# A change to a kernel

A Trainium2 kernel in raw Bass. Each change is traced through the code before it is run; then its result is given, and at the end why.

## The inputs

From the reference program:

~~~python
D_MODEL = 1024
BATCH = 1
SEQ = 1024
DEPTH = 1
HEAD_DIM = 64
SWA_Q_HEADS = 8
SWA_KV_HEADS = 2
SWA_GROUP = SWA_Q_HEADS // SWA_KV_HEADS
WINDOW = 128
SWA_BLOCK = 128
DIFF_HEADS = 4
DIFF_QBLOCK = 128
ROPE_THETA = 10000.0
N_EXPERTS = 32
TOP_K = 4
D_FF = D_MODEL
SWIGLU_LIMIT = 7.0
SWIGLU_ALPHA = 1.702
MOE_BLOCK = 128
RMS_EPS = 1e-5
SWA_Q_W = SWA_Q_HEADS * HEAD_DIM
SWA_KV_W = SWA_KV_HEADS * HEAD_DIM
DIFF_QK_W = DIFF_HEADS * 2 * HEAD_DIM
DIFF_V_W = DIFF_HEADS * 2 * HEAD_DIM
IN_SPLITS = (SWA_Q_W, SWA_KV_W, SWA_KV_W, DIFF_QK_W, DIFF_QK_W, DIFF_V_W, D_MODEL, D_MODEL)
IN_WIDTH = sum(IN_SPLITS)
kernel_name = "hybrid_swa_sink_diffattn_gated_moe"
_drawn_inputs = setup_inputs
def setup_inputs(seed: int = 0) -> dict:
    key = jax.random.key(seed)
    ks = jax.random.split(key, 22)
    n = lambda k, shape, s: jax.random.normal(k, shape, jnp.float32) * s
    L, D, E, F = DEPTH, D_MODEL, N_EXPERTS, D_FF
    return {
        "x": n(ks[0], (BATCH, SEQ, D), 1.0),
        "attn_norm_g": 1.0 + n(ks[1], (L, D), 0.01),
        "w_in": n(ks[2], (L, D, IN_WIDTH), D ** -0.5),
        "b_in": n(ks[3], (L, IN_WIDTH), 0.02),
        "swa_sinks": n(ks[4], (L, SWA_Q_HEADS), 0.5),
        "diff_lambda_q1": n(ks[5], (L, HEAD_DIM), 0.1),
        "diff_lambda_k1": n(ks[6], (L, HEAD_DIM), 0.1),
        "diff_lambda_q2": n(ks[7], (L, HEAD_DIM), 0.1),
        "diff_lambda_k2": n(ks[8], (L, HEAD_DIM), 0.1),
        "diff_subln_g": 1.0 + n(ks[9], (L, 2 * HEAD_DIM), 0.01),
        "w_swa_out": n(ks[10], (L, SWA_Q_W, D), SWA_Q_W ** -0.5),
        "w_diff_out": n(ks[11], (L, DIFF_V_W, D), DIFF_V_W ** -0.5),
        "w_o": n(ks[12], (L, D, D), D ** -0.5),
        "ffn_norm_g": 1.0 + n(ks[13], (L, D), 0.01),
        "router_w": n(ks[14], (L, D, E), D ** -0.5),
        "router_b": n(ks[15], (L, E), 0.01),
        "w1": n(ks[16], (L, E, D, 2 * F), D ** -0.5),
        "b1": n(ks[17], (L, E, 2 * F), 0.01),
        "w2": n(ks[18], (L, E, F, D), F ** -0.5),
        "b2": n(ks[19], (L, E, D), 0.01),
        "final_norm_g": 1.0 + n(ks[20], (D,), 0.01),
    }
def setup_inputs(seed=0):
    import zlib
    import numpy as np
    out = dict(_drawn_inputs(seed))
    spreads = {}
    factors = {'swa_sinks': 7.391,
     'diff_lambda_q1': 29.08,
     'diff_subln_g': 7.894,
     'b1': 8.0,
     'b2': 46.537,
     'final_norm_g': 200.0,
     'ffn_norm_g': 2.922,
     'router_b': 8.872}
    for name, (base, spread) in spreads.items():
        noise = np.random.default_rng([zlib.crc32(name.encode()), seed]).standard_normal(out[name].shape)
        drawn = base * np.exp(spread * noise) if base else spread * noise
        out[name] = __import__('jax').numpy.asarray(drawn.astype(out[name].dtype))
    for name, factor in factors.items():
        out[name] = (out[name] * factor).astype(out[name].dtype)
    return out
~~~

## The kernel

This version passes the check below. Parts that the changes do not touch are left out, as marked.

~~~python
import numpy as np
from contextlib import ExitStack
import concourse.bass as bass
from concourse import mybir
F32 = mybir.dt.float32
BF16 = mybir.dt.bfloat16
I32 = mybir.dt.int32
U32 = mybir.dt.uint32
ALU = mybir.AluOpType
ACT = mybir.ActivationFunctionType
AX = mybir.AxisListType
P = 128
D = 1024
S = 1024
NT = S // P
KD = D // P
# ... lines 17 to 19 left out
NEXP, TOPK = 32, 4
FF = 1024
# ... lines 22 to 27 left out
CHUNKS = [(C_QA, 512), (C_KA, 256), (C_QB, 512), (C_KB, 512), (C_VB, 512)]
# ... lines 29 to 33 left out
def shape_constants():
    q, k = np.arange(P)[:, None], np.arange(P)[None, :]
    ident = np.eye(P, dtype=np.float32)
    causal = np.where(k <= q, 0.0, NEG).astype(np.float32)
    before = np.where(k > q, 0.0, NEG).astype(np.float32)
# ... lines 39 to 53 left out
SLABS = [(d, 0) for d in range(AHEAD)] + [(d, 1) for d in range(AHEAD)] + [(d, br) for d in range(AHEAD, KD) for br in range(2)]
SLOT_OF = [(n + 2, 1) if n < 2 else (n, 2) if n < 4 else (n % 4, n // 4 + 2 * (n % 4 // 2)) for n in range(len(SLABS))]
# ... lines 56 to 63 left out
    return [i - 1, i] if i else [0]
# ... lines 65 to 76 stand in the diff
    ctx = ExitStack()
    with ctx:
        def sb(name, shape, dt=F32):
            return ctx.enter_context(nc.sbuf_tensor(name, shape, dt))
        def sem(name):
            return ctx.enter_context(nc.semaphore(name))
        pair = [ctx.enter_context(nc.psum_tensor(f"pair{i}", [P, 1024], F32)) for i in range(2)]
        bank = [pair[i // 2][:, 512 * (i % 2):512 * (i % 2 + 1)] for i in range(4)]
        bank += [ctx.enter_context(nc.psum_tensor(f"bank{i}", [P, 512], F32))[:, :] for i in range(4, 8)]
        ident, causal, band = tabs_s[:, 0:P], tabs_s[:, 2 * P:3 * P], tabs_s[:, P:3 * P]
        small = sb("small", [P, 256])
        eps_c = small[:, 0:1]
# ... lines 89 to 98 left out
        lamv = sb("lamv", [P, 4 * HD])
        early = sb("early", [P, D + NCAT + 2 * NT * HD])
        g1_b = early[:, 0:D]
# ... lines 102 to 118 stand in the diff
        vb = reg_kv[:, 4096:8192].rearrange("p (t e) -> p t e", t=NT)
        wo_s = reg_kv.rearrange("p (k n) -> p k n", k=KD)
        wch = [reg_w[:, i * 4096:(i + 1) * 4096] for i in range(2)]
        obn = reg_w[:, 4096:8192].rearrange("p (t j e) -> p t j e", t=NT, j=4)
        mixT = reg_w.rearrange("p (k n) -> p k n", k=KD)
# ... lines 124 to 133 left out
        ring = [reg_ka[:, 0:1024], reg_ka[:, 1024:2048], reg_g[:, 0:1024], reg_g[:, 1024:2048]]
# ... lines 135 to 137 left out
        sg = [[early[:, (2 * b + c) * 512:(2 * b + c + 1) * 512] for c in range(2)] for b in range(2)]
# ... lines 139 to 167 left out
        def _(sp):
# ... lines 169 to 172 left out
            def load_chunk(c):
                at, n = CHUNKS[c]
# ... lines 175 to 198 left out
            def load_gate(n):
                d, br = SLABS[n]
                slot, _ = SLOT_OF[n]
# ... lines 202 to 240 left out
        def _(act):
# ... lines 242 to 272 left out
            def exps(u):
                kind, i, j = UNITS[u]
                n = len(keys_of(UNITS[u])) * P
                for c in range(2):
# ... lines 277 to 280 left out
                    if kind == "swa":
                        for h in range(4):
                            at = 4 * c + h
# ... lines 284 to 506 left out
        def _(pe):
# ... lines 508 to 621 left out
            def fill(at, n):
                for x in range(at, at + n):
                    g, k = divmod(x, KD)
                    d, half = divmod(g, 2)
                    slot, use = SLOT_OF[d]
# ... lines 627 to 634 left out
            def gates(m):
                d, half = m // 2, m % 2
                for br in gates_of(m):
                    slot, use = SLOT_OF[SLABS.index((d, br))]
# ... lines 639 to 684 left out
QB = 32
NG = P // QB
NPAD = 168
NBLOCKS = S * TOPK // QB + NEXP
PAIRS = NBLOCKS // 2
ROWS = S + QB
DG = D // NG
FG = FF // NG
TABROWS = NEXP * S + 6 * QB
W1P, W2P = 8, 4
# ... lines 695 to 709 stand in the diff
    n = np.zeros((P, 65), np.int32)
    pay = n[:, 0:64].reshape(P, NT, TOPK, 2)
    pay[:, :, :, 0] = NG * (P * np.arange(NT)[None, :, None] + p[:, None, None])
# ... lines 713 to 722 stand in the diff
    ident = tabs_s[:, 0:P]
    xn_d = nc.dram_tensor("xn_rows", [ROWS, D], F32, kind="Internal").ap()
    acc_d = nc.dram_tensor("acc_rows", [ROWS, D], F32, kind="Internal").ap()
# ... lines 726 to 728 left out
    with ExitStack() as ctx:
        def sb(name, shape, dt=F32):
            return ctx.enter_context(nc.sbuf_tensor(name, shape, dt))
# ... lines 732 to 804 stand in the diff
        o_proj, x2_done, bias_split = sem("o_proj"), sem("x2_done"), sem("bias_split")
# ... lines 806 to 813 stand in the diff
        idx_in, xg_in = [sem("idx_in0"), sem("idx_in1")], [sem("xg_in0"), sem("xg_in1")]
        idxg_ready, idxs_ready = sem("idxg_ready"), sem("idxs_ready")
# ... lines 816 to 823 stand in the diff
        w1_d = a["w1"][0].rearrange("e (k p) n -> e k p n", p=P)
        w2_d = a["w2"][0].rearrange("e (h k p) n -> e h p k n", p=P, k=2)
        fin_d = a["out"][0].rearrange("(t p) n -> t p n", p=P)
# ... lines 827 to 838 stand in the diff
                sp.dma_start(b2_all[32 * r:32 * r + 32, :], a["b2"][0]).then_inc(bias_in, 16)
            sp.dma_start(g2_b, a["ffn_norm_g"][0].partition_broadcast(P)).then_inc(route_in, 16)
# ... lines 841 to 850 stand in the diff
            sp.dma_start(xn_d[S:ROWS, :], junk[0:QB, :]).then_inc(zero_out, 16)
            sp.dma_start(acc_d[S:ROWS, :], junk[0:QB, :]).then_inc(zero_out, 16)
            for t in range(NT):
                sp.wait_ge(x2_done, 2 * (t + 1))
                sp.dma_start(acc_d[t * P:(t + 1) * P, :], x2[:, t, :]).then_inc(acc_out, 16)
                sp.wait_ge(xn_ready, t + 1)
                sp.dma_start(xn_d[t * P:(t + 1) * P, :], xn[t % 2]).then_inc(xn_out[t % 2], 16)
                if t == 3:
                    sp.wait_ge(bias_split, 1)
                    for q in range(W1P // 2, W1P):
# ... lines 861 to 896 stand in the diff
            for t in range(NT):
                sp.dma_start(fin[t], acc_d[t * P:(t + 1) * P, :]).then_inc(f_in[t], 16)
            for t in range(NT):
# ... lines 900 to 909 stand in the diff
                for k in range(TOPK):
                    at = t * TOPK + k
                    pool.indirect_dma_start(out=tab_d, out_offset=bass.IndirectOffsetOnAxis(ap=posi[:, at:at + 1].bitcast(U32), axis=0),
                                            in_=pay[:, t, k, :], in_offset=None).then_inc(tab_out, 16)
# ... lines 914 to 922 left out
            def scatter(n, b):
                pool.wait_ge(y_taken, n + 3)
                pool.wait_ge(rows_added, n * 16 + 32)
                pool.tensor_tensor(idxs[b][:, :], idxa[:, bass.ds(n, 1), 0], group, ALU.add).then_inc(idxs_ready, 1)
                pool.wait_ge(idxs_ready, n + 1)
                pool.sem_inc(scatter_go, 1)
                pool.indirect_dma_start(out=acc_parts, out_offset=bass.IndirectOffsetOnAxis(ap=idxs[b][:, :].bitcast(U32), axis=0),
                                        in_=yrow[b], in_offset=None, compute_op=ALU.add).then_inc(rows_added, 16)
            for n in range(2):
                pool.dma_start(spare[:, 8 + n:9 + n], fcs[0:1, n:n + 1]).then_inc(rows_added, 16)
            pool.wait_ge(zero_out, 32)
            pool.wait_ge(acc_out, 16 * NT)
            for n in range(2):
                pool.wait_ge(xn_out[n], 16 * NT // 2)
# ... lines 937 to 939 left out
            n_iters = block_iters(pool)
# ... lines 941 to 950 left out
        def _(act):
# ... lines 952 to 981 left out
            def sigmoid(n):
                act.wait_ge(gate_min, n + 1)
                act.activation(sg, gl, ACT.Sigmoid, scale=SWIGLU_ALPHA).then_inc(sig_ready, 1)
            def weigh_y(n, b):
# ... lines 986 to 994 stand in the diff
            load_slots(3, 1, 1)
# ... lines 996 to 1013 left out
        def _(dve):
# ... lines 1015 to 1028 left out
            def residual(t, half):
                if half == 0:
                    dve.wait_ge(x_back[t], 16)
                v = x2[:, t, half * 512:(half + 1) * 512]
                dve.wait_ge(o_proj, 2 * t + half + 1)
                dve.tensor_tensor(v, v, bank[2 + half][:, :], ALU.add).then_inc(x2_done, 1)
# ... lines 1035 to 1041 stand in the diff
                if t >= 2:
                    dve.wait_ge(xn_turned, 2 * (t - 1))
                    dve.wait_ge(xn_out[t % 2], 16 * (t // 2))
# ... lines 1045 to 1055 left out
            def best(t):
# ... lines 1057 to 1069 left out
                with nc.allow_low_precision(reason="counts of 0 and 1"):
# ... lines 1071 to 1077 stand in the diff
                dve.tensor_tensor(placed[:, :, :], hot[t % 2][:, :, :], row_of[:, :].unsqueeze(1).to_broadcast([P, TOPK, NEXP]), ALU.mult)
                dve.tensor_scalar(pay_f[:, t, :, 1], ex[:, t, :], rexs[:, t:t + 1], None, ALU.mult)
# ... lines 1080 to 1086 left out
            for t in range(NT + 2):
# ... lines 1088 to 1099 left out
                if t == 1:
# ... lines 1101 to 1133 stand in the diff
            def choose(n, b):
                dve.tensor_scalar(sel[b][:, :], e_all[:, bass.ds(n, 1)].to_broadcast([96, QB]), part_e[0:96, :], None, ALU.is_equal).then_inc(sel_ready, 1)
            def swiglu(n, b):
                dve.wait_ge(up_done, n + 1)
                dve.tensor_scalar(gl, up_bank[b][:, 0:FG], SWIGLU_LIMIT, None, ALU.min).then_inc(gate_min, 1)
                dve.tensor_scalar(ul, up_bank[b][:, FG:2 * FG], SWIGLU_LIMIT, -SWIGLU_LIMIT, ALU.min, ALU.max).then_inc(up_taken, 1)
                dve.drain()
# ... lines 1141 to 1157 stand in the diff
                    dve.wait_ge(up_done, n - 1)
                dve.transpose(xT[b], xg[b]).then_inc(xT_ready, 1)
            turn_x(0, 0, 0)
            choose(0, 0)
# ... lines 1162 to 1175 stand in the diff
                        choose(n + 1, m)
# ... lines 1177 to 1184 left out
        def _(pe):
# ... lines 1186 to 1230 left out
            pe.wait_ge(x2_done, 2 * NT)
# ... lines 1232 to 1253 stand in the diff
                pe.wait_ge(sel_ready, n + 1)
                for c in range(NG):
                    pe.matmul(up_bank[b][QB * c:QB * c + QB, :].rearrange("p (h k q) -> p h k q", h=2, q=QB), sel[b][:, :],
                              b1p[:, :].rearrange("p (h k j q) -> p j h k q", h=2, j=NG, q=QB)[:, c], start=False, stop=False)
            def down(n, b, loaded):
# ... lines 1259 to 1261 left out
                pe.wait_ge(act_ready, n + 1)
                for k in range(KD):
                    if k % 2 == 0:
# ... lines 1265 to 1276 stand in the diff
            up(0, 0, 16, range(4, 8))
            with pe.Fori(0, PAIRS) as i:
# ... lines 1279 to 1292 stand in the diff
_INS = ["x", "attn_norm_g", "w_in", "b_in", "swa_sinks", "diff_lambda_q1", "diff_lambda_k1", "diff_lambda_q2", "diff_lambda_k2",
        "diff_subln_g", "w_swa_out", "w_diff_out", "w_o", "ffn_norm_g", "router_w", "router_b", "w1", "b1", "w2", "b2", "final_norm_g"]
# ... lines 1295 to 1301 stand in the diff
        arrays[f"in_{name}"] = v
# ... lines 1303 to 1307 left out
~~~

## The check

Each version is built for the chip and then run in the instruction-level simulator with its race detector on. The run must end, and the outputs must be finite and agree with the reference within bounds. A version can fail by a data race, a semaphore race, a deadlock, NaN or inf, wrong values, a read of memory that it has not written, or a refusal by the build. The simulator fills memory that was never written with NaN and refuses most reads of bytes that still belong to an earlier tile. The race detector takes semaphore waits and drains, with what follows from them, as order. Queue order serves between TensorE's matmuls and transposes, except in the row-tile case below; on another engine it does not order a compute instruction's write after an earlier compute instruction's read, whatever the distance. It also counts as data races, when nothing orders them, two engines on one PSUM bank and 32-partition quadrant, reads included; two matmuls from different row tiles of one tiling mode into one bank and quadrant; and two Pool instructions in which different Q7 cores both read or both write the same 16 partitions, the cores being counted from each operand's start partition. A wait on an engine's compute instruction covers its earlier compute instructions. Most reads of SBUF or PSUM bytes last written under another tensor's name are refused, padding included.

## Change 1, to the kernel above

~~~diff
--- before.py
+++ after.py
@@ -65,12 +65,13 @@
 def program(nc, a):
     with ExitStack() as kept:
         tabs_s = kept.enter_context(nc.sbuf_tensor("tabs_s", [P, 3 * P], F32))
-        reg_h = kept.enter_context(nc.sbuf_tensor("reg_h", [P, 8192], F32))
-        reg_r = kept.enter_context(nc.sbuf_tensor("reg_r", [P, 3 * 8192], F32))
+        big = kept.enter_context(nc.sbuf_tensor("big", [P, 6 * 8192], F32))
         x_back = [kept.enter_context(nc.semaphore(f"x_back{t}")) for t in range(NT)]
-        attention_half(nc, a, tabs_s, reg_h, reg_r, x_back)
-        expert_half(nc, a, tabs_s, reg_h, reg_r, x_back)
-def attention_half(nc, a, tabs_s, reg_h, reg_r, x_back):
+        attention_half(nc, a, tabs_s, big, x_back)
+        expert_half(nc, a, tabs_s, big, x_back)
+def region(big, r):
+    return big[:, r * 8192:(r + 1) * 8192]
+def attention_half(nc, a, tabs_s, big, x_back):
     tabs, rope = shape_constants()
     tabs_d = nc.inline_tensor(tabs, name="masks_table").ap()
     rope_d = nc.inline_tensor(rope, name="rope_table").ap()
@@ -102,17 +103,13 @@
         bias_b = early[:, D:D + NCAT]
         cos_s = early[:, D + NCAT:D + NCAT + NT * HD].rearrange("p (t d) -> p t d", t=NT)
         sin_s = early[:, D + NCAT + NT * HD:].rearrange("p (t d) -> p t d", t=NT)
-        reg_qa = sb("reg_qa", [P, 4096])
-        reg_qb = sb("reg_qb", [P, 4096])
-        reg_ka = sb("reg_ka", [P, 2048])
-        reg_p = reg_r[:, 0:8192]
-        reg_w = reg_r[:, 8192:16384]
-        reg_kv = reg_r[:, 16384:]
-        reg_g = sb("reg_g", [P, 2048])
-        hT = reg_h[:, :].rearrange("p (k n) -> p k n", k=KD)
-        x2 = reg_h[:, :].rearrange("p (t n) -> p t n", t=NT)
-        qaT = reg_qa[:, :].rearrange("p (j n) -> p j n", j=4)
-        qbT = reg_qb[:, :].rearrange("p (j n) -> p j n", j=4)
+        reg_p, reg_w, reg_kv, reg_h = region(big, 0), region(big, 1), region(big, 3), region(big, 4)
+        reg_qa, reg_qb = region(big, 2)[:, 0:4096], region(big, 2)[:, 4096:8192]
+        reg_ka, reg_g = region(big, 5)[:, 0:2048], region(big, 5)[:, 2048:4096]
+        hT = reg_h.rearrange("p (k n) -> p k n", k=KD)
+        x2 = reg_h.rearrange("p (t n) -> p t n", t=NT)
+        qaT = reg_qa.rearrange("p (j n) -> p j n", j=4)
+        qbT = reg_qb.rearrange("p (j n) -> p j n", j=4)
         kaT = reg_ka[:, 0:1024]
         va = reg_ka[:, 1024:2048].rearrange("p (t e) -> p t e", t=NT)
         kbT = reg_kv[:, 0:4096].rearrange("p (j n) -> p j n", j=4)
@@ -695,15 +692,27 @@
 SWIGLU_LIMIT, SWIGLU_ALPHA = 7.0, 1.702
 def expert_constants():
     p = np.arange(P)
-    f = np.zeros((P, 640), np.float32)
+    f = np.zeros((P, 480), np.float32)
     f[:, 0:32] = np.arange(32)[None, :]
     f[:, 32:64] = 32 * np.arange(32)[None, :]
     f[:, 64:96] = S * np.arange(32)[None, :]
-    f[:, 96:96 + NPAD] = np.arange(NPAD)[None, :]
-    f[:, 264:264 + 32] = (p[:, None] <= np.arange(32)[None, :])
-    f[:, 296] = p % 32
-    f[:, 304:304 + NPAD] = QB * np.arange(NPAD)[None, :]
-    f[:, 480:608] = 1.0
+    f[:, 96:128] = (p[:, None] <= np.arange(32)[None, :])
+    f[:, 128:224] = 1.0
+    f[:, 224:256] = (p[:, None] == np.arange(32)[None, :] + 1)
+    f[:, 256] = p % 32
+    first, last = p == 0, p == NEXP - 1
+    f[:, 257] = np.where(first | last, 0, 32)
+    f[:, 258] = np.where(first, 4096, np.where(last, -1, p))
+    f[:, 259] = np.where(last, 999, -1)
+    f[:, 260] = ~last
+    f[:, 261] = np.where(last, 1, 2)
+    f[:, 262] = p + 1
+    f[:, 263] = p
+    n = np.arange(NPAD)
+    q = np.zeros((32, 4, NPAD), np.float32)
+    q[:, 0], q[:, 1] = n % 2, -(n % 2)
+    q[:, 2] = np.where(n % 2, -1 - n // 2, n // 2)
+    q[:, 3] = np.where(n % 2, -1, n)
     b = np.zeros((P, 257), np.float32)
     b[:, 0:128] = (p[:, None] < p[None, :])
     b[:, 128:257] = 1.0
@@ -713,10 +722,11 @@
     n[:, 64] = p // QB
     tab = np.zeros((TABROWS, 2), np.int32)
     tab[:, 0] = NG * (S + np.arange(TABROWS) % QB)
-    return f, b, n, tab
-def expert_half(nc, a, tabs_s, reg_h, reg_r, x_back):
-    fc, bc, ic, tab0 = expert_constants()
+    return f, q.reshape(32, 4 * NPAD), b, n, tab
+def expert_half(nc, a, tabs_s, big, x_back):
+    fc, qc, bc, ic, tab0 = expert_constants()
     fc_d = nc.inline_tensor(fc, name="count_table").ap()
+    qc_d = nc.inline_tensor(qc, name="turn_table").ap()
     bc_d = nc.inline_tensor(bc, name="order_table").ap()
     ic_d = nc.inline_tensor(ic, name="token_table").ap()
     tab0_d = nc.inline_tensor(tab0, name="unused_slots").ap()
@@ -732,73 +742,88 @@
         def sem(name):
             return ctx.enter_context(nc.semaphore(name))
         bank = [ctx.enter_context(nc.psum_tensor(f"xbank{i}", [P, 512], F32)) for i in range(8)]
-        x2 = reg_h[:, :].rearrange("p (t n) -> p t n", t=NT)
-        mixT = reg_r[:, 8192:16384].rearrange("p (k n) -> p k n", k=KD)
-        wo_s = reg_r[:, 16384:].rearrange("p (k n) -> p k n", k=KD)
-        w1_hi = sb("w1_hi", [P, 8192])
-        w1_half = [reg_r[:, 0:8192].rearrange("p (k n) -> p k n", k=4), w1_hi[:, :].rearrange("p (k n) -> p k n", k=4)]
-        w1k = [w1_half[k // 4][:, k % 4, :] for k in range(KD)]
-        w2r = reg_r[:, 8192:16384].rearrange("p (k n) -> p k n", k=KD)
-        next_lo = reg_r[:, 16384:].rearrange("p (k n) -> p k n", k=4)
-        lo_from = reg_r[:, :].rearrange("p (s k n) -> p s k n", s=3, k=4)
-        w2q = [w2r[:, 2 * q:2 * q + 2, :] for q in range(W2P)]
-        stage = sb("stage", [P, 6 * D])
+        x2 = region(big, 4).rearrange("p (t n) -> p t n", t=NT)
+        mixT = region(big, 1).rearrange("p (k n) -> p k n", k=KD)
+        wo_s = region(big, 3).rearrange("p (k n) -> p k n", k=KD)
+        slots = big[:, :].rearrange("p (s r k n) -> p s r k n", s=2, r=3, k=4)
+        w1k = [[slots[:, b, 0 if k < 4 else 2, k % 4, :] for k in range(KD)] for b in range(2)]
+        w2q = [[slots[:, b, 1, q, :].rearrange("p (k n) -> p k n", k=2) for q in range(4)] for b in range(2)]
+        w2r = [region(big, 3 * b + 1).rearrange("p (k n) -> p k n", k=KD) for b in range(2)]
+        stage, routing = region(big, 5)[:, 0:6 * D], region(big, 5)[:, 6 * D:]
         xn = [stage[:, 0:D], stage[:, D:2 * D]]
         xnT = [stage[:, (2 + n) * D:(3 + n) * D].rearrange("p (k s) -> p k s", k=KD) for n in range(2)]
         g2_b, junk = stage[:, 4 * D:5 * D], stage[:, 5 * D:6 * D]
-        b1_all, b2_all = w1_hi[0:96, 0:2 * FF], w1_hi[0:96, 2 * FF:2 * FF + D]
-        b1_left, b2_left = w1_hi[0:96, 4 * D:6 * D], w1_hi[0:96, 6 * D:7 * D]
+        lists = stage[0:96, 4 * D:6 * D]
+        b1_all, b2_all = region(big, 2)[0:96, 0:2 * FF], region(big, 2)[0:96, 2 * FF:2 * FF + D]
+        b1_left, b2_left = region(big, 2)[0:96, 4 * D:6 * D], region(big, 2)[0:96, 6 * D:7 * D]
+        taken = [0]
+        def rt(n, rows=P):
+            at = taken[0]
+            taken[0] += n
+            assert taken[0] <= 2 * D
+            return routing[0:rows, at:at + n]
         b1p = sb("b1p", [96, 2 * FF], BF16)
         b2p = sb("b2p", [96, D], BF16)
-        fcs = sb("fcs", [P, 640])
-        bcs = sb("bcs", [P, 257], BF16)
+        fcs = rt(480)
+        bcs = rt(130).bitcast(BF16)[:, 0:257]
         tok = sb("tok", [P, 65], I32)
         pay = tok[:, 0:64].rearrange("p (t k v) -> p t k v", t=NT, k=TOPK)
         pay_f = tok[:, 0:64].bitcast(F32).rearrange("p (t k v) -> p t k v", t=NT, k=TOPK)
         group = tok[:, 64:65]
-        posi = sb("posi", [P, NT * TOPK], I32)
+        posi = rt(NT * TOPK).bitcast(I32)
         idxa = sb("idxa", [P, NPAD, 2], I32)
         gate_a = idxa[:, :, :].bitcast(F32)
         e_all = sb("e_all", [96, NPAD])
-        listf = sb("listf", [P, 4, NPAD])
-        listi = sb("listi", [P, 4, NPAD], I32)
+        listi = sb("listi", [1, 2, NPAD], I32)
+        events = sb("events", [1, 3, NEXP], I32)
         iters_i = sb("iters_i", [P, 1], I32)
-        rw = sb("rw", [P, KD * NEXP])
-        rw_v = rw[:, :].rearrange("p (k e) -> p k e", k=KD)
-        rb_b = sb("rb_b", [P, NEXP])
-        sm = sb("sm", [P, 256])
-        lg = [sb(f"lg{n}", [P, NEXP]) for n in range(2)]
-        hot = [sb(f"hot{n}", [P, TOPK, NEXP]) for n in range(2)]
-        placed = sb("placed", [P, TOPK, NEXP])
-        row_of = sb("row_of", [P, NEXP])
-        maskb = sb("maskb", [P, NT, NEXP], BF16)
-        over = sb("over", [32, 32])
-        past = sb("past", [32, NPAD])
-        xg = [stage[:, n * DG:(n + 1) * DG] for n in range(2)]
-        xT = [stage[:, D + n * DG:D + (n + 1) * DG] for n in range(2)]
-        gl, ul, sg = (stage[:, 2 * D + n * FG:2 * D + (n + 1) * FG] for n in range(3))
-        act_s = stage[:, 3 * D:3 * D + FG]
-        actT = [stage[:, 3 * D + (n + 1) * FG:3 * D + (n + 2) * FG] for n in range(2)]
-        yrow = [stage[:, 4 * D + n * DG:4 * D + (n + 1) * DG] for n in range(2)]
+        rw_v = rt(KD * NEXP).rearrange("p (k e) -> p k e", k=KD)
+        rb_b = rt(NEXP)
+        sm = rt(232)
+        sm3 = sb("sm3", [P, 32])
+        lg = [rt(NEXP) for n in range(2)]
+        hot = [rt(TOPK * NEXP).rearrange("p (k e) -> p k e", k=TOPK) for n in range(2)]
+        placed = rt(TOPK * NEXP).rearrange("p (k e) -> p k e", k=TOPK)
+        row_of = rt(NEXP)
+        maskb = rt(NT * NEXP // 2).bitcast(BF16).rearrange("p (t e) -> p t e", t=NT)
+        l32 = lists[0:32, :]
+        past, turn_q, hot_p = l32[:, 0:NPAD], l32[:, 168:168 + NPAD], l32[:, 336:336 + NPAD]
+        over, diag_k, diag_t, more, perm, event_of = (l32[:, 512 + 32 * n:544 + 32 * n] for n in range(6))
+        step_e = l32[:, 704:800]
+        l_cols = l32[:, 800:864]
+        row_f, dummy_f = lists[0:1, 1024:1024 + NPAD], lists[0:1, 1200:1200 + NPAD]
+        over_n = lists[0:1, 1400:1402]
+        loop_s = sb("loop_s", [P, 11 * DG])
+        part = [loop_s[:, n * DG:(n + 1) * DG] for n in range(11)]
+        xg, xT, actT, yrow = part[0:2], part[2:4], part[4:6], part[6:8]
+        gl, ul, sg = part[8:11]
+        part_e = sb("part_e", [P, 1])
         sel = [sb(f"sel{n}", [96, QB], BF16) for n in range(2)]
         idxg = [sb(f"idxg{n}", [P, 1], I32) for n in range(2)]
         idxs = [sb(f"idxs{n}", [P, 1], I32) for n in range(2)]
         spare = sb("spare", [1, 16])
         iota_e, iota_32e, iota_se = fcs[:, 0:32], fcs[:, 32:64], fcs[:, 64:96]
-        iota_n, upto = fcs[:, 96:96 + NPAD], fcs[:, 264:296]
-        part_e, iota_qn, ones_f = fcs[:, 296:297], fcs[:, 304:304 + NPAD], fcs[:, 480:608]
+        upto, ones_f, follow = fcs[0:32, 96:128], fcs[0:32, 128:224], fcs[0:32, 224:256]
+        part_c = fcs[:, 256:257]
+        key_mul, key_add, time_add, load_mul, load_add, next_c, expert_c = (fcs[0:32, 257 + n:258 + n] for n in range(7))
+        turn_c = loop_s[0:32, 8 * DG:8 * DG + 4 * NPAD]
+        odd_n, not_odd_n, back_n, even_n = (turn_c[:, n * NPAD:(n + 1) * NPAD] for n in range(4))
         tri, ones_b, one_b = bcs[:, 0:P], bcs[:, P:2 * P], bcs[:, 256:257]
-        eps_c = sm[:, 0:1]
+        eps_c = sm3[:, 0:1]
         ss2, rms2, rstd2 = sm[:, 8:16], sm[:, 16:24], sm[:, 24:32]
         top = sm[:, 32:96].rearrange("p (t k) -> p t k", t=NT)
         topi = sm[:, 96:160].bitcast(U32).rearrange("p (t k) -> p t k", t=NT)
         ex = sm[:, 160:192].rearrange("p (t k) -> p t k", t=NT)
         topf = [sm[:, 192 + 4 * n:196 + 4 * n] for n in range(2)]
         posf = sm[:, 200:204]
-        nb, end_c, count = sm[0:32, 204:205], sm[0:32, 205:206], sm[0:32, 206:207]
+        count, key, rank_c, row_c, span_c, in_a, t_a, t_b, t_c, gap_c, late_c, load_c, n_less = (l_cols[:, n:n + 1] for n in range(13))
+        nb, nb_e = l_cols[:, 16:17], l_cols[:, 16:18]
+        nb_p, ex_p, np_e = l_cols[:, 20:21], l_cols[:, 21:22], l_cols[:, 20:22]
+        end_c, n_c, ex_next, ends = l_cols[:, 24:25], l_cols[:, 25:26], l_cols[:, 26:27], l_cols[:, 24:27]
+        thr_c, load_e, slot_c = l_cols[:, 28:29], l_cols[:, 29:30], l_cols[:, 30:31]
         root_c = sm[:, 207:208]
         ntop, exs, rexs = sm[:, 208:216], sm[:, 216:224], sm[:, 224:232]
-        ss3, rms3, rstd3 = sm[:, 232:240], sm[:, 240:248], sm[:, 248:256]
+        ss3, rms3, rstd3 = sm3[:, 8:16], sm3[:, 16:24], sm3[:, 24:32]
         const_in, route_in, bias_in = sem("const_in"), sem("route_in"), sem("bias_in")
         setup, order_in, tab_in, zero_out = sem("setup"), sem("order_in"), sem("tab_in"), sem("zero_out")
         xn_out, acc_out = [sem("xn_out0"), sem("xn_out1")], sem("acc_out")
@@ -806,8 +831,10 @@
         rms2_ready, xn_ready, xn_turned, xnT_act, xnT_dve = (sem(n) for n in ("rms2_ready", "xn_ready", "xn_turned", "xnT_act", "xnT_dve"))
         logits_done, top_ready, ex_ready, mask_ready = (sem(n) for n in ("logits_done", "top_ready", "ex_ready", "mask_ready"))
         rank_done, rank_taken, place_ready, tab_out = (sem(n) for n in ("rank_done", "rank_taken", "place_ready", "tab_out"))
-        count_done, nb_ready, end_done, past_ready, blocks_done, list_ready = (
-            sem(n) for n in ("count_done", "nb_ready", "end_done", "past_ready", "blocks_done", "list_ready"))
+        count_done, key_ready, key_done, perm_ready, perm_done, nb_ready, end_done, past_ready, blocks_done = (
+            sem(n) for n in ("count_done", "key_ready", "key_done", "perm_ready", "perm_done", "nb_ready", "end_done", "past_ready", "blocks_done"))
+        time_ready, time_done, event_ready, event_done, rows_ready, list_ready = (
+            sem(n) for n in ("time_ready", "time_done", "event_ready", "event_done", "rows_ready", "list_ready"))
         w1_in, w1_used = [sem(f"w1_in{q}") for q in range(W1P)], [sem(f"w1_used{q}") for q in range(W1P)]
         w2_in, w2_used = [sem(f"w2_in{q}") for q in range(W2P)], [sem(f"w2_used{q}") for q in range(W2P)]
         up_done, y_done = w1_used[W1P - 1], w2_used[W2P - 1]
@@ -816,8 +843,7 @@
         xT_ready = sem("xT_ready")
         gate_min, up_taken, sig_ready, act_ready, sel_ready = (sem(n) for n in ("gate_min", "up_taken", "sig_ready", "act_ready", "sel_ready"))
         y_taken, rows_added = sem("y_taken"), sem("rows_added")
-        gather_go, scatter_go, refill_go = sem("gather_go"), sem("scatter_go"), sem("refill_go")
-        w1_filled = [sem(f"w1_filled{k}") for k in range(4)]
+        gather_go, scatter_go = sem("gather_go"), sem("scatter_go")
         f_g, f_in, f_rms, f_ready, f_out = sem("f_g"), [sem(f"f_in{t}") for t in range(NT)], sem("f_rms"), sem("f_ready"), sem("f_out")
         fin = [x2[:, t, :] for t in range(NT)]
         fin_g, fin_junk = stage[:, 4 * D:5 * D], stage[:, 5 * D:6 * D]
@@ -827,12 +853,13 @@
         up_bank, y_bank = [bank[0], bank[1]], [bank[4], bank[5]]
         N_ROUTE = (KD + 2) * 16
         def block_iters(eng):
-            eng.wait_ge(list_ready, 1)
+            eng.wait_ge(rows_ready, 1)
             return eng.value_load(iters_i[0:1, 0:1], min_val=NEXP // 2, max_val=PAIRS)
         block = ctx.enter_context(nc.Block())
         @block.sync
         def _(sp):
-            sp.dma_start(fcs[:, :], fc_d).then_inc(const_in, 16)
+            sp.dma_start(fcs, fc_d).then_inc(const_in, 16)
+            sp.dma_start(turn_c, qc_d).then_inc(const_in, 16)
             sp.dma_start(tok[:, :], ic_d).then_inc(const_in, 16)
             for r in range(3):
                 sp.dma_start(b1_all[32 * r:32 * r + 32, :], a["b1"][0]).then_inc(bias_in, 16)
@@ -841,10 +868,10 @@
             rw_d = a["router_w"][0].rearrange("(m b j q) e -> j m b q e", m=2, j=NG, q=QB)
             for k in range(KD):
                 sp.dma_start(rw_v[:, k, :], rw_d[k // 2, k % 2]).then_inc(route_in, 16)
-            sp.dma_start(rb_b[:, :], a["router_b"][0].partition_broadcast(P)).then_inc(route_in, 16)
+            sp.dma_start(rb_b, a["router_b"][0].partition_broadcast(P)).then_inc(route_in, 16)
             sp.dma_start(tab_d, tab0_d).then_inc(tab_in, 16)
             def first_w1(q):
-                sp.dma_start(w1k[q], w1_d[0, q]).then_inc(w1_in[q], 16)
+                sp.dma_start(w1k[0][q], w1_d[0, q]).then_inc(w1_in[q], 16)
             for q in range(W1P // 2):
                 first_w1(q)
             sp.wait_ge(setup, 2)
@@ -861,36 +888,38 @@
                         first_w1(q)
             sp.wait_ge(o_proj, 2 * NT)
             for q in range(W2P):
-                sp.dma_start(w2q[q], w2_d[0, q]).then_inc(w2_in[q], 16)
+                sp.dma_start(w2q[0][q], w2_d[0, q]).then_inc(w2_in[q], 16)
+            def load_last(k):
+                sp.wait_ge(w1_in[k], 16)
+                sp.dma_start(w1k[1][k], w1_d[NEXP - 1, k]).then_inc(w1_in[k], 16)
             for k in range(4):
-                sp.wait_ge(w1_in[k], 16)
-                sp.dma_start(next_lo[:, k, :], w1_d[1, k]).then_inc(w1_in[k], 16)
+                load_last(k)
+            sp.wait_ge(acc_out, 16 * NT)
+            sp.wait_ge(rms2_ready, NT)
+            sp.wait_ge(xn_ready, NT)
+            for q in range(W2P):
+                sp.wait_ge(w2_in[q], 16)
+                sp.dma_start(w2q[1][q], w2_d[NEXP - 1, q]).then_inc(w2_in[q], 16)
+            sp.wait_ge(tab_out, 16 * NT * TOPK)
+            for n in range(2):
+                sp.wait_ge(xn_out[n], 16 * NT // 2)
             sp.wait_ge(list_ready, 1)
-            def load_hi(i, ended):
-                for k in range(4, KD):
-                    sp.wait_ge(w1_used[k], ended)
-                    sp.dma_start(w1k[k], w1_d[bass.ds(i + 1, 1), k].rearrange("o p n -> (o p) n")).then_inc(w1_in[k], 16)
-            def load_w2(i, ended):
+            for k in range(4, KD):
+                load_last(k)
+            with sp.Fori(0, NEXP - 1) as j:
+                freed = sp.value_load(events[0:1, 0, bass.ds(j, 1)], min_val=1, max_val=NBLOCKS + 1)
+                e = sp.value_load(events[0:1, 1, bass.ds(j, 1)], min_val=0, max_val=NEXP - 1)
+                slot = sp.value_load(events[0:1, 2, bass.ds(j, 1)], min_val=0, max_val=1)
+                for k in range(KD):
+                    sp.wait_ge(w1_used[k], freed)
+                    sp.wait_ge(w1_in[k], j * 16 + 32)
+                    sp.dma_start(slots[:, bass.ds(slot, 1), 0 if k < 4 else 2, k % 4, :].rearrange("p o n -> p (o n)"),
+                                 w1_d[bass.ds(e, 1), k].rearrange("o p n -> (o p) n")).then_inc(w1_in[k], 16)
                 for q in range(W2P):
-                    sp.wait_ge(w2_used[q], ended)
-                    sp.dma_start(w2q[q], w2_d[bass.ds(i + 1, 1), q].rearrange("o p k n -> (o p) k n")).then_inc(w2_in[q], 16)
-            def load_next_lo(i, ended, k):
-                sp.wait_ge(w1_filled[k], ended)
-                sp.dma_start(next_lo[:, k, :], w1_d[bass.ds(i + 2, 1), k].rearrange("o p n -> (o p) n")).then_inc(w1_in[k], 16)
-            with sp.Fori(0, NEXP - 2) as i:
-                ended = sp.value_load(listi[0:1, 2, bass.ds(i, 1)], min_val=1, max_val=NBLOCKS)
-                load_hi(i, ended)
-                load_next_lo(i, ended, 0)
-                load_w2(i, ended)
-                for k in range(1, 4):
-                    load_next_lo(i, ended, k)
-            ended = sp.value_load(listi[0:1, 2, NEXP - 2:NEXP - 1], min_val=1, max_val=NBLOCKS)
-            for k in range(4, KD):
-                sp.wait_ge(w1_used[k], ended)
-                sp.dma_start(w1k[k], w1_d[NEXP - 1, k]).then_inc(w1_in[k], 16)
-            for q in range(W2P):
-                sp.wait_ge(w2_used[q], ended)
-                sp.dma_start(w2q[q], w2_d[NEXP - 1, q]).then_inc(w2_in[q], 16)
+                    sp.wait_ge(w2_used[q], freed)
+                    sp.wait_ge(w2_in[q], j * 16 + 32)
+                    sp.dma_start(slots[:, bass.ds(slot, 1), 1, q, :].rearrange("p o n -> p (o n)").rearrange("p (k n) -> p k n", k=2),
+                                 w2_d[bass.ds(e, 1), q].rearrange("o p k n -> (o p) k n")).then_inc(w2_in[q], 16)
             n_iters = block_iters(sp)
             sp.wait_ge(rows_added, n_iters * 32 + 48)
             sp.dma_start(fin_g, a["final_norm_g"].partition_broadcast(P)).then_inc(f_g, 16)
@@ -900,10 +929,14 @@
                 sp.wait_ge(f_ready, t + 1)
                 sp.dma_start(fin_d[t], fin[t]).then_inc(f_out, 16)
             sp.wait_ge(f_out, 16 * NT)
+            for k in range(KD):
+                sp.wait_ge(w1_in[k], 16 * (NEXP + 1))
+            for q in range(W2P):
+                sp.wait_ge(w2_in[q], 16 * (NEXP + 1))
         @block.gpsimd
         def _(pool):
-            pool.dma_start(bcs[:, :], bc_d).then_inc(order_in, 16)
-            pool.wait_ge(const_in, 32)
+            pool.dma_start(bcs, bc_d).then_inc(order_in, 16)
+            pool.wait_ge(const_in, 48)
             pool.wait_ge(tab_in, 16)
             for t in range(NT):
                 pool.wait_ge(place_ready, t + 1)
@@ -986,9 +1019,9 @@
                 act.wait_ge(y_done, n + 1)
                 act.wait_ge(rows_added, n * 16 + 16)
                 act.activation(yrow[b], y_bank[b][:, 0:DG], ACT.Copy, scale=gate_a[:, bass.ds(n, 1), 1]).then_inc(y_taken, 1)
-            n_iters = block_iters(act)
             act.sem_inc(y_taken, 2)
             act.wait_ge(tab_out, 16 * NT * TOPK)
+            n_iters = block_iters(act)
             load_slots(0, 0, 0)
             load_slots(1, 1, 0)
             load_slots(2, 0, 1)
@@ -1035,7 +1068,7 @@
             def norm(t):
                 if t == 0:
                     dve.wait_ge(route_in, N_ROUTE)
-                    dve.wait_ge(const_in, 2 * 16)
+                    dve.wait_ge(const_in, 3 * 16)
                 dve.wait_ge(rms2_ready, t + 1)
                 dve.reciprocal(rstd2[:, t:t + 1], rms2[:, t:t + 1])
                 dve.drain()
@@ -1071,7 +1104,7 @@
                     dve.tensor_reduce(maskb[:, t, :], hot[t % 2][:, :, :].rearrange("p k e -> p e k"), AX.X, ALU.add).then_inc(mask_ready, 1)
             def place(t):
                 dve.wait_ge(rank_done, t + 1)
-                dve.tensor_tensor(row_of[:, :], bank[t % 2][:, 64:64 + NEXP], iota_se, ALU.add).then_inc(rank_taken, 1)
+                dve.tensor_tensor(row_of, bank[t % 2][:, 64:64 + NEXP], iota_se, ALU.add).then_inc(rank_taken, 1)
                 dve.wait_ge(ex_ready, t + 1)
                 dve.reciprocal(rexs[:, t:t + 1], exs[:, t:t + 1])
                 dve.drain()
@@ -1101,33 +1134,77 @@
                     split_bias(b2_all, b2_left, b2p).then_inc(bias_split, 1)
             dve.wait_ge(count_done, 1)
             dve.tensor_copy(count, bank[2][0:32, 0:1])
-            dve.drain()
-            dve.tensor_scalar(over[:, :], iota_32e[0:32, :], count, None, ALU.is_lt)
-            dve.drain()
-            dve.tensor_reduce(nb, over[:, :], AX.X, ALU.add)
-            dve.drain()
-            dve.tensor_scalar(nb, nb, 1.0, None, ALU.max).then_inc(nb_ready, 1)
+            dve.tensor_copy(nb_e[:, 1:2], expert_c)
+            dve.tensor_copy(part_e[:, :], part_c)
+            dve.drain()
+            dve.tensor_scalar(over, iota_32e[0:32, :], count, None, ALU.is_lt)
+            dve.drain()
+            dve.tensor_reduce(nb, over, AX.X, ALU.add)
+            dve.drain()
+            dve.tensor_scalar(nb, nb, 1.0, None, ALU.max)
+            dve.drain()
+            dve.scalar_tensor_tensor(out=key, in0=nb, scalar=key_mul, in1=key_add, op0=ALU.mult, op1=ALU.add)
+            dve.drain()
+            dve.tensor_scalar(diag_k, ident[0:32, 0:32], key, None, ALU.mult).then_inc(key_ready, 1)
+            dve.wait_ge(key_done, 1)
+            dve.tensor_scalar(more, bank[3][0:32, 0:32], key, None, ALU.is_gt)
+            dve.drain()
+            dve.tensor_reduce(rank_c, more, AX.X, ALU.add)
+            dve.drain()
+            dve.tensor_scalar(perm, iota_e[0:32, :], rank_c, None, ALU.is_equal).then_inc(perm_ready, 1)
+            dve.wait_ge(perm_done, 1)
+            dve.tensor_copy(np_e, bank[2][0:32, 8:10]).then_inc(nb_ready, 1)
             dve.wait_ge(end_done, 1)
-            dve.tensor_copy(end_c, bank[3][0:32, 64:65])
-            dve.drain()
-            dve.tensor_scalar(past[:, :], iota_n[0:32, :], end_c, None, ALU.is_ge).then_inc(past_ready, 1)
-            dve.tensor_copy(listf[0:1, 2, 0:NEXP], bank[3][0:1, 0:NEXP])
+            dve.tensor_copy(ends, bank[3][0:32, 64:67])
+            dve.drain()
+            dve.scalar_tensor_tensor(out=turn_q, in0=odd_n, scalar=n_c, in1=back_n, op0=ALU.mult, op1=ALU.add)
+            dve.tensor_tensor(gap_c, ex_next, ex_p, ALU.subtract)
+            dve.tensor_scalar(row_c, nb_p, -float(QB), None, ALU.mult)
+            dve.drain()
+            dve.tensor_scalar(past, turn_q, end_c, None, ALU.is_ge)
+            dve.tensor_scalar(step_e, ones_f, gap_c, None, ALU.mult)
+            dve.scalar_tensor_tensor(out=row_c, in0=gap_c, scalar=float(S), in1=row_c, op0=ALU.mult, op1=ALU.add)
+            dve.tensor_copy(listi[0:1, 0, 0:1], n_c[0:1, :])
+            dve.drain()
+            dve.sem_inc(past_ready, 1)
+            dve.scalar_tensor_tensor(out=span_c, in0=end_c, scalar=2.0, in1=n_c, op0=ALU.mult, op1=ALU.subtract)
+            dve.tensor_scalar(t_a, end_c, 2.0, -2.0, ALU.mult, ALU.add)
+            dve.tensor_tensor(late_c, n_c, time_add, ALU.add)
+            dve.tensor_scalar(iters_i[0:1, :], listi[0:1, 0, 0:1], 1, None, ALU.arith_shift_right)
+            dve.drain()
+            dve.tensor_scalar(in_a, span_c, 1.0, None, ALU.is_le)
+            dve.tensor_tensor(t_b, late_c, span_c, ALU.subtract)
+            dve.drain()
+            dve.tensor_tensor(t_a, t_a, t_b, ALU.subtract)
+            dve.scalar_tensor_tensor(out=load_e, in0=gap_c, scalar=in_a, in1=ex_p, op0=ALU.mult, op1=ALU.add)
+            dve.tensor_scalar(slot_c, in_a, -1.0, 1.0, ALU.mult, ALU.add)
+            dve.drain()
+            dve.scalar_tensor_tensor(out=t_c, in0=t_a, scalar=in_a, in1=t_b, op0=ALU.mult, op1=ALU.add)
+            dve.drain()
+            dve.tensor_scalar(diag_t, ident[0:32, 0:32], t_c, None, ALU.mult).then_inc(time_ready, 1)
+            dve.tensor_scalar(thr_c, t_c, 1.0, None, ALU.add)
+            dve.tensor_scalar(dummy_f, even_n[0:1, :], n_c[0:1, :], None, ALU.is_ge)
             dve.wait_ge(blocks_done, 1)
+            dve.scalar_tensor_tensor(out=row_f, in0=turn_q[0:1, :], scalar=float(QB), in1=bank[6][0:1, 0:NPAD], op0=ALU.mult, op1=ALU.add)
             dve.tensor_copy(e_all[:, :], bank[2][0:96, 128:128 + NPAD])
-            dve.tensor_scalar(listf[0:1, 0, :], bank[2][0:1, 128:128 + NPAD], float(NEXP - 1), 16.0, ALU.min, ALU.mult)
-            dve.drain()
-            dve.scalar_tensor_tensor(out=listf[0:1, 1, :], in0=e_all[0:1, :], scalar=float(S), in1=iota_qn[0:1, :],
-                                     op0=ALU.mult, op1=ALU.add)
-            dve.tensor_scalar(listi[0:1, 0, :], listf[0:1, 0, :], 16.0, None, ALU.add)
-            dve.tensor_copy(listi[0:1, 2, 0:NEXP], listf[0:1, 2, 0:NEXP])
-            dve.drain()
-            dve.scalar_tensor_tensor(out=listi[0:1, 1, :], in0=bank[6][0:1, 0:NPAD], scalar=-float(QB), in1=listf[0:1, 1, :],
-                                     op0=ALU.mult, op1=ALU.add)
-            dve.scalar_tensor_tensor(out=listf[0:1, 3, :], in0=bank[6][0:1, 0:NPAD], scalar=0.0, in1=iota_n[0:1, :],
-                                     op0=ALU.add, op1=ALU.is_equal)
-            dve.drain()
-            dve.tensor_scalar(listi[0:1, 3, :], listf[0:1, 3, :], 2.0, None, ALU.mult)
-            dve.tensor_scalar(iters_i[0:1, :], listi[0:1, 2, NEXP - 1:NEXP], 1, None, ALU.arith_shift_right)
+            dve.drain()
+            dve.scalar_tensor_tensor(out=listi[0:1, 1, :], in0=dummy_f, scalar=float(NEXP * S), in1=row_f, op0=ALU.mult, op1=ALU.max)
+            dve.drain()
+            dve.sem_inc(rows_ready, 1)
+            dve.scalar_tensor_tensor(out=hot_p, in0=bank[6][0:32, 192:192 + NPAD], scalar=next_c, in1=not_odd_n,
+                                     op0=ALU.subtract, op1=ALU.is_equal)
+            dve.wait_ge(time_done, 1)
+            dve.tensor_scalar(more, bank[3][0:32, 96:128], t_c, None, ALU.is_lt)
+            dve.drain()
+            dve.tensor_reduce(n_less, more, AX.X, ALU.add)
+            dve.drain()
+            dve.tensor_scalar(event_of, iota_e[0:32, :], n_less, None, ALU.is_equal)
+            dve.scalar_tensor_tensor(out=load_c, in0=n_less, scalar=load_mul, in1=load_add, op0=ALU.mult, op1=ALU.add)
+            dve.drain()
+            dve.sem_inc(event_ready, 1)
+            dve.wait_ge(event_done, 1)
+            dve.tensor_scalar(listi[0:1, 0, :], bank[7][0:1, 0:NPAD], 16.0, 16.0, ALU.mult, ALU.add)
+            dve.tensor_copy(events[0:1, :, :], bank[7][0:1, 192:288].rearrange("p (v j) -> p v j", v=3))
             dve.drain()
             dve.sem_inc(list_ready, 1)
             dve.drain()
@@ -1141,17 +1218,9 @@
                 dve.scalar_tensor_tensor(out=ul, in0=ul, scalar=1.0, in1=gl, op0=ALU.add, op1=ALU.mult)
                 dve.drain()
                 dve.wait_ge(sig_ready, n + 1)
-                dve.tensor_tensor(act_s, ul, sg, ALU.mult)
-                dve.drain()
-                dve.transpose(actT[b], act_s).then_inc(act_ready, 1)
-            def refill(n):
-                loaded = dve.value_load(listi[0:1, 0, bass.ds(n, 1)], min_val=16, max_val=16 * NEXP)
-                slot = dve.value_load(listi[0:1, 3, bass.ds(n, 1)], min_val=0, max_val=2)
-                for k in range(4):
-                    dve.wait_ge(w1_used[k], n)
-                    dve.wait_ge(w1_in[k], loaded)
-                    dve.sem_inc(refill_go, 1)
-                    dve.tensor_copy(w1k[k], lo_from[:, bass.ds(slot, 1), k, :].rearrange("p o n -> p (o n)")).then_inc(w1_filled[k], 1)
+                dve.tensor_tensor(gl, ul, sg, ALU.mult)
+                dve.drain()
+                dve.transpose(actT[b], gl).then_inc(act_ready, 1)
             def turn_x(n, b, half):
                 dve.wait_ge(xg_in[b], half * 16 + 16)
                 if not isinstance(n, int) or n >= 2:
@@ -1162,14 +1231,12 @@
             choose(1, 1)
             turn_x(1, 1, 0)
             n_iters = block_iters(dve)
-            refill(1)
             swiglu(0, 0)
             turn_x(2, 0, 1)
             with dve.Fori(0, PAIRS) as i:
                 with dve.If(i < n_iters):
                     for m in range(2):
                         n = i * 2 + (m + 1)
-                        refill(n + 1)
                         swiglu(n, 1 - m)
                         turn_x(n + 2, 1 - m, i + (m + 1))
                         dve.wait_ge(y_done, n)
@@ -1232,22 +1299,32 @@
             for t in range(NT):
                 ins = pe.matmul(bank[2][0:32, 0:1], maskb[:, t, :], one_b, start=(t == 0), stop=(t == NT - 1))
             ins.then_inc(count_done, 1)
+            pe.wait_ge(key_ready, 1)
+            pe.matmul(bank[3][0:32, 0:32], ones_f[:, 0:32], diag_k, start=True, stop=True).then_inc(key_done, 1)
+            pe.wait_ge(perm_ready, 1)
+            pe.matmul(bank[2][0:32, 8:10], perm, nb_e, start=True, stop=True).then_inc(perm_done, 1)
             pe.wait_ge(nb_ready, 1)
-            pe.matmul(bank[3][0:1, 0:NEXP], nb, upto[0:32, :], start=True, stop=True)
-            pe.matmul(bank[3][0:32, 64:65], upto[0:32, :], nb, start=True, stop=True).then_inc(end_done, 1)
+            pe.matmul(bank[3][0:32, 64:65], upto, nb_p, start=True, stop=True)
+            pe.matmul(bank[3][0:32, 65:66], ones_f[:, 0:32], nb_p, start=True, stop=True)
+            pe.matmul(bank[3][0:32, 66:67], follow, ex_p, start=True, stop=True).then_inc(end_done, 1)
             pe.wait_ge(past_ready, 1)
-            pe.matmul(bank[6][0:1, 0:NPAD], nb, past[:, :], start=True, stop=True)
-            pe.matmul(bank[2][0:96, 128:128 + NPAD], ones_f[0:32, 0:96], past[:, :], start=True, stop=True).then_inc(blocks_done, 1)
+            pe.matmul(bank[6][0:1, 0:NPAD], row_c, past, start=True, stop=True)
+            pe.matmul(bank[2][0:96, 128:128 + NPAD], step_e, past, start=True, stop=True)
+            pe.matmul(bank[6][0:32, 192:192 + NPAD], ones_f[:, 0:32], past, start=True, stop=True).then_inc(blocks_done, 1)
+            pe.wait_ge(time_ready, 1)
+            pe.matmul(bank[3][0:32, 96:128], ones_f[:, 0:32], diag_t, start=True, stop=True).then_inc(time_done, 1)
+            pe.wait_ge(event_ready, 1)
+            pe.matmul(bank[7][0:1, 0:NPAD], load_c, hot_p, start=True, stop=True)
+            pe.matmul(bank[7][0:1, 192:224], thr_c, event_of, start=True, stop=True)
+            pe.matmul(bank[7][0:1, 224:256], load_e, event_of, start=True, stop=True)
+            pe.matmul(bank[7][0:1, 256:288], slot_c, event_of, start=True, stop=True).then_inc(event_done, 1)
             def up(n, b, loaded, ks):
                 for k in ks:
-                    if k < 4 and not isinstance(n, int):
-                        pe.wait_ge(w1_filled[k], n)
-                    else:
-                        pe.wait_ge(w1_in[k], loaded)
+                    pe.wait_ge(w1_in[k], loaded)
                     for c in range(NG):
                         ins = pe.matmul(up_bank[b][QB * c:QB * c + QB, :].rearrange("p (h k q) -> p h k q", h=2, q=QB),
                                         xT[b][:, QB * k:QB * k + QB],
-                                        w1k[k].rearrange("p (h k j q) -> p j h k q", h=2, j=NG, q=QB)[:, c],
+                                        w1k[b][k].rearrange("p (h k j q) -> p j h k q", h=2, j=NG, q=QB)[:, c],
                                         start=(k == 0), stop=(k == KD - 1))
                     ins.then_inc(w1_used[k], 1)
             def up_bias(n, b):
@@ -1265,12 +1342,13 @@
                         pe.wait_ge(w2_in[k // 2], loaded)
                     for j in range(NG):
                         ins = pe.matmul(y_bank[b][QB * j:QB * j + QB, 0:DG], actT[b][:, QB * k:QB * k + QB],
-                                        w2r[:, k, j * DG:(j + 1) * DG], start=False, stop=(k == KD - 1))
+                                        w2r[b][:, k, j * DG:(j + 1) * DG], start=False, stop=(k == KD - 1))
                     if k % 2 == 1:
                         ins.then_inc(w2_used[k // 2], 1)
             def weights_of(n):
-                return pe.value_load(listi[0:1, 0, bass.ds(n, 1)], min_val=16, max_val=16 * NEXP)
+                return pe.value_load(listi[0:1, 0, bass.ds(n, 1)], min_val=16, max_val=16 * (NEXP + 1))
             n_iters = block_iters(pe)
+            pe.wait_ge(list_ready, 1)
             pe.wait_ge(xT_ready, 1)
             up(0, 0, 16, range(0, 4))
             up_bias(0, 0)
@@ -1279,14 +1357,13 @@
                 with pe.If(i < n_iters):
                     for m in range(2):
                         n, b = i * 2 + (m + 1), 1 - m
+                        now = weights_of(n)
                         pe.wait_ge(xT_ready, n + 1)
                         pe.wait_ge(up_taken, n)
-                        up(n, b, None, range(0, 4))
-                        now = weights_of(n)
+                        up(n, b, now, range(0, 4))
                         up_bias(n, b)
-                        up(n, b, now, range(4, 6))
+                        up(n, b, now, range(4, 7))
                         before = weights_of(i * 2 + m)
-                        up(n, b, now, range(6, 7))
                         down(i * 2 + m, m, before)
                         up(n, b, now, range(7, 8))
             down(n_iters * 2, 0, weights_of(n_iters * 2))
@@ -1295,7 +1372,7 @@
 def kernel(**inputs):
     import concourse.bacc as bacc
     from concourse.bass_utils import run_bass_kernel_spmd
-    nc = bacc.Bacc("TRN2", target_bir_lowering=False, num_devices=1)
+    nc = bacc.Bacc("TRN2", target_bir_lowering=False, num_devices=1, dynamic_dma_scratch_size=8192)
     arrays, args = {}, {}
     for name in _INS:
         v = np.ascontiguousarray(inputs[name])
~~~

### Trace

1. The hunks in order.
   - `program`: one tensor `big` (6 regions of 8192 fp32 columns) replaces `reg_h` and `reg_r`.
   - `attention_half`: its regions become views of `big`.
   - Constants: `fcs` shrinks to 480 columns, and a turn table `qc` is added.
   - Expert allocations: `stage` and `routing` become region 5, and `fcs`, `bcs`, `sm`, `maskb` and others come from `rt(...)`. `loop_s`, `sm3`, `events` and `part_e` are new, and `w1_hi` is gone.
   - Semaphores: key, perm, time, event and rows are added; `refill_go` and `w1_filled` are removed.
   - SP: expert 31 is loaded into slot 1, then 31 events run. Pool waits `const_in` 48, and Act's `block_iters` moves.
   - DVE/PE: new sort and list arithmetic on banks 2, 3, 6 and 7, no refill, and a weight slot per block parity.
   - `Bacc`: `dynamic_dma_scratch_size=8192`.

2. Space, expert half, in bytes per partition. `big` 196608 + `tabs_s` 1536 = 198144. Add `b1p` 4096, `b2p` 2048, `tok` 260, `idxa` 1344, `e_all` 672, `listi` 1344, `events` 384, `sm3` 128, `loop_s` 11264, `sel` 128, and about 250 of small padded ones: about 220100. With 8 KiB of scratch out of 224 KiB, 221184 remain. Attention half: 198144 + 1024 + 1024 + 17408 = 217600, with lines 89-98 left out. The printed sums fit.

3. `rt` total: 480+130+32+256+32+232+64+256+128+32+128 = 1770, under 2048. `turn_c` ends at 2048+672 = 2720 of 2816 columns in `loop_s`. It overlaps `gl`, `ul` and `sg`; its last DVE reader is `hot_p`, which is drained before `swiglu`, and `sg` follows `gate_min`. That closes.

4. Names: `x2`, `mixT` and `wo_s` are read in the expert half under `big`, where the attention half wrote them. `loop_s`, `events` and `part_e` are written before they are read.

5. Is the sort right? Key for expert 0 is 4096, for 31 is -1, for the others 32*nb+p, so ranks are distinct. `perm` gives nb and expert by rank, `upto` gives ends, and `follow` gives the next expert. Even turn n takes row n/2; odd turn takes N-1-n//2. An A event has time 2e-2 (even), a B event 2N-1-2e (odd), and rank 31 has 999. All are distinct, so `event_of` is a permutation and j = 0..30 skips the last.

6. Weight counts. Block 0 (position 0, no p) gives 16. Block 1 at position 31 gives load_c = 1, hence 32. Event 0 gives (0+2)*16+16 = 48, and event 30 gives 528 = 16*33, the final SP wait. SP waits `j * 16 + 32` before each load, so one load per semaphore is in flight. For N even, dummy block N waits on the load at position m-1, which fills slot 0. The count closes.

7. DVE hazards: each pair such as `span_c` then `in_a`, `t_a` then `t_c`, and `listi[0:1, 0, 0:1]` then `iters_i` has a `dve.drain()` between. `rows_ready` follows the drain after `listi` row 1, and row 0 is later written at other bytes than Act reads.

8. PSUM: bank 3 gets `key`, then `ends` after `nb_ready`, then `time` after `time_ready`, each after the DVE read. Bank 2 columns 8:10 follow `perm_ready`. Bank 6 is written once after `past_ready`; bank 7 is read after `event_done`. All K=32 matmuls start at partition 0, so they share a row tile.

9. Overwriting old regions. Region 2 (biases) is loaded after `bias_split`. Regions 1 and 3 follow `o_proj` 16. Region 4 (`x2`) follows `acc_out`, `rms2_ready` and `xn_ready`, which cover DMA, Act and DVE readers. `fin` later reuses region 4: every slot-1 load is needed by some odd block, so its PE wait precedes `rows_added`.

10. Region 5 is overwritten by `load_last(k)` for k = 4..7. `w1k[1][7]` is `slots[:, 1, 2, 3, :]`, columns 6144:8192 of region 5, exactly `routing`. Its first 480 columns are `fcs`. SP waits before it: `tab_out` 16*32, `xn_out`, `list_ready` 1, and `w1_in[7]` 16. Is every reader of `fcs` covered? DVE is, through `list_ready`. PE is, through `event_done`, which DVE waited for.

11. Pool remains. After its last `tab_out` scatter it runs `pool.dma_start(spare[:, 8 + n:9 + n], fcs[0:1, n:n + 1]).then_inc(rows_added, 16)` for n = 0, 1. This is unchanged, and `fcs` used to be its own tensor that nothing overwrote. Now the source is partition 0, columns 6144 and 6145 of region 5, the first eight bytes of `w1k[1][7]` in that partition.

12. Does some wait cover this read? It finishes on `rows_added`. SP first waits on `rows_added` after its whole event loop. `tab_out` comes from DMAs issued before it; the Trainium skill's DMA page says DMAs are not ordered by engine or queue, only by the completion semaphore. `xn_out` and `acc_out` are SP's own. The `list_ready` chain runs through `count_done`, `key_done`, `end_done`, `blocks_done`, `time_done` and `event_done`, between PE and DVE, with no printed `rows_added` in it. Pool's left-out lines 914-922 come before the read or define helpers, and a wait there would not make SP wait for the DMA.

13. Could the reverse order hold, the read after the write? Pool's waits before it are `const_in`, `tab_in` and `place_ready`, none on `w1_in`. The read and the write are thus unordered both ways. The values in `spare` are not used by the output, but the race detector counts the accesses.

14. Weighing: the list arithmetic, counts, banks and printed space hold. The `fcs` read by Pool's two small DMAs against the W1 load into region 5 has no order on any schedule, and the simulator reaches it before the block loop. The forecast is a data race in SBUF.

Verdict before the run: it fails with a data race (chance of passing: 6 in 100).

### Result

The version failed with a data race.

~~~text
RaceCondition: Single-core race (core 0)
WRITE(big) without proper synchronization with prior op READ(big) that updates rows_added to 16, but this WRITE only waited on rows_added >= 0. Both are SDMA packets (numbered per (queue, engine) ring, over the whole run, in the order their producers registered them): prior is packets on SWDGE queue 0 (qPoolDynamic) engines 0 (#33 on engine 0); current is packets on HWDGE queue of SP (qSPDynamicHW) engines 0,1,2,3,4,5,6,7,8,9,10,11,12,13,14,15 (#116 on engine 0): different DMA queues, and nothing but a waited semaphore orders packets across queues. Remedy: wait the earlier DMA's semaphore befo [cut]
Prior Instruction I-4831 :  PL DMACopy out=[dt.float32@spare_set+8:[[16, 1], [1, 1]]] in=[dt.float32@big_set+47104:[[49152, 1], [1, 1]]] queue=qPoolDynamic mode=Copy oob_is_err=True cce_op=AluOpType.bypass single_packet=False ant_dge_precooked=False  update:S[rows_added]+=16
Current Instruction I-4458 :  SP DMACopy wait:S[w1_in7]>=16 out=[dt.float32@big_set+47104:[[49152, 128], [1, 2048]]] in=[dt.float32@in_w1_set+66846720:[[2048, 128], [1, 2048]]] queue=qSPDynamicHW mode=Copy oob_is_err=True cce_op=AluOpType.bypass single_packet=False ant_dge_precooked=True  update:S[w1_in7]+=16
~~~

## Trying a fix

Steps 10 to 13 found it: I-4831 is Pool's read of `fcs` at column 47104, which is 40960 + 6144, and I-4458 is `load_last(7)`, ordered by `w1_in7` >= 16 only. The two DMAs need a source that no weight load overwrites, such as `tok`.

~~~diff
--- before.py
+++ after.py
@@ -963,5 +963,5 @@
                                         in_=yrow[b], in_offset=None, compute_op=ALU.add).then_inc(rows_added, 16)
             for n in range(2):
-                pool.dma_start(spare[:, 8 + n:9 + n], fcs[0:1, n:n + 1]).then_inc(rows_added, 16)
+                pool.dma_start(spare[:, 8 + n:9 + n], pay_f[0:1, 0, n, 0:1]).then_inc(rows_added, 16)
             pool.wait_ge(zero_out, 32)
             pool.wait_ge(acc_out, 16 * NT)
~~~

`tok` is a tensor of its own. Pool waits `const_in` 48 after its load, and DVE writes only the other word of each `pay_f` pair, before `place_ready`. The words read are zeros, and `rows_added` still gets 32. No count or space changes. What remains is a second fault later in the run, such as a left-out access by Act to `sm` or `junk` in region 5. Chance of passing: 77 in 100.

The patched version passed the check.

The pass confirms that `tok` is a safe source and that the list arithmetic and space hold in the simulator; it was not run on a chip. The patch cures the fault and gives up no overlap and no part of the change. "`w1_in7` >= 16 only" is false: SP also waits on `tab_out`, `xn_out` and `list_ready` before that load, though none covers Pool's read. That only the second word of each `pay_f` pair is written leans partly on left-out lines.

## Why change 1 failed

As the message puts it, nothing but a waited semaphore orders DMA packets on different queues, and the Trainium skill's DMA page tells authors to wait on the first DMA's completion semaphore. Before the change `fcs` was its own tensor, and no weight load reached it.

Nothing orders the pair on the chip either, but the read cannot damage the weights, and printed code never reads those `spare` columns.

The trace in hindsight. The forecast was right. Steps 10 to 12 decided it, and the message confirms the pair and the missing wait.

Step 8 is false in "Bank 6 is written once after `past_ready`". Two matmuls write it, at columns 0:168 and 192:360. Both are issued no later than the one that signals `blocks_done`, and their columns are disjoint, so the slip does no harm.

Steps 12 and 13 rest partly on Pool's left-out lines; the message settles that no wait there orders this pair. Step 7 on what Act reads also leans on left-out code. The pass of the patched version supports the fit in step 2 and the order and list arithmetic of steps 3 to 9, in the simulator.

To carry over. When separate tensors are folded into one region that later loads overwrite, list every remaining reader of each alias, small DMAs used only for their semaphore increment included. Check that the overwriting DMA is issued after the completion of each compute reader and of each DMA reader on another queue, by a wait of its issuer or by a chain of waits (and, for compute readers, explicit drains) that leads to it.
